# A change to a kernel

A Trainium2 kernel in Tile. Each change is traced through the code before it is run; then its result is given, and at the end why.

## The inputs

From the reference program:

~~~python
D_MODEL = 1024
BATCH = 1
SEQ = 512
DEPTH = 2
GRID_W = 64
CTX_LEN = 256
EPS = 1e-6
N_REC = (DEPTH + 1) // 2
N_ATT = DEPTH // 2
A_HEADS = 4
A_KEY = 128
A_VAL = D_MODEL // (2 * A_HEADS)
A_QK = A_HEADS * A_KEY
A_V = A_HEADS * A_VAL
B_HEADS = 4
B_VAL = D_MODEL // (2 * B_HEADS)
B_KEY = B_VAL // 2
B_QK = B_HEADS * B_KEY
B_V = B_HEADS * B_VAL
B_GATE_RANK = 16
GLA_GATE_NORM = 16.0
LA_CHUNK = 32
REC_WIDTHS = (A_QK, A_QK, A_QK, A_V, A_V, B_QK, B_QK, B_V, B_GATE_RANK, B_GATE_RANK, B_V)
REC_IN = sum(REC_WIDTHS)
REC_OUT = A_V + B_V
C_HEAD_DIM = 64
C_HEADS = D_MODEL // C_HEAD_DIM
C_KV_HEADS = 4
C_Q = C_HEADS * C_HEAD_DIM
C_KV = C_KV_HEADS * C_HEAD_DIM
WINDOW = 128
ATT_BLOCK = 128
ROPE_BASE = 10000.0
FFN_HIDDEN = -(-(8 * D_MODEL) // (3 * 256)) * 256
kernel_name = 'hybrid_hgrn2_gla_swa_dit_block'
_drawn_inputs = setup_inputs
def setup_inputs(seed: int = 0) -> dict:
    key = jax.random.key(seed)
    ks = jax.random.split(key, 19)
    def nrm(k, shape, fan_in, gain=1.0):
        return jax.random.normal(k, shape, jnp.float32) * (gain * fan_in ** -0.5)
    return {
        'x': jax.random.normal(ks[0], (BATCH, SEQ, D_MODEL), jnp.float32),
        'c': jax.random.normal(ks[1], (BATCH, D_MODEL), jnp.float32),
        'ctx': jax.random.normal(ks[2], (BATCH, CTX_LEN, D_MODEL), jnp.float32),
        'c_ctx': jax.random.normal(ks[3], (D_MODEL,), jnp.float32),
        'ada_w': nrm(ks[4], (DEPTH, D_MODEL, 6 * D_MODEL), D_MODEL, 0.5),
        'ada_b': 0.02 * jax.random.normal(ks[5], (DEPTH, 6 * D_MODEL), jnp.float32),
        'norm_g': 1.0 + 0.05 * jax.random.normal(ks[6], (DEPTH, 4, D_MODEL), jnp.float32),
        'rec_w_in': nrm(ks[7], (N_REC, D_MODEL, REC_IN), D_MODEL),
        'rec_w_out': nrm(ks[8], (N_REC, REC_OUT, D_MODEL), REC_OUT),
        'rec_lb_logits': 0.5 * jax.random.normal(ks[9], (N_REC + 1, 2, A_QK), jnp.float32),
        'rec_w_g2': nrm(ks[10], (N_REC, 2, B_GATE_RANK, B_QK), B_GATE_RANK),
        'rec_b_g2': 0.1 * jax.random.normal(ks[11], (N_REC, 2, B_QK), jnp.float32),
        'rec_gn_a': 1.0 + 0.05 * jax.random.normal(ks[12], (N_REC, A_VAL), jnp.float32),
        'rec_gn_b': 1.0 + 0.05 * jax.random.normal(ks[13], (N_REC, B_VAL), jnp.float32),
        'att_w_qkv': nrm(ks[14], (N_ATT, D_MODEL, C_Q + 2 * C_KV), D_MODEL),
        'att_w_o': nrm(ks[15], (N_ATT, C_Q, D_MODEL), C_Q),
        'att_sink': 0.5 * jax.random.normal(ks[16], (N_ATT, C_HEADS), jnp.float32),
        'ffn_w_in': nrm(ks[17], (DEPTH, D_MODEL, 2 * FFN_HIDDEN), D_MODEL),
        'ffn_w_out': nrm(ks[18], (DEPTH, FFN_HIDDEN, D_MODEL), FFN_HIDDEN),
    }
def setup_inputs(seed=0):
    import zlib
    import numpy as np
    out = dict(_drawn_inputs(seed))
    spreads = {}
    factors = {'rec_lb_logits': 6.447,
     'rec_b_g2': 5.602,
     'rec_gn_a': 5.418,
     'rec_gn_b': 5.057,
     'att_sink': 8.0}
    for name, (base, spread) in spreads.items():
        noise = np.random.default_rng([zlib.crc32(name.encode()), seed]).standard_normal(out[name].shape)
        drawn = base * np.exp(spread * noise) if base else spread * noise
        out[name] = __import__('jax').numpy.asarray(drawn.astype(out[name].dtype))
    for name, factor in factors.items():
        out[name] = (out[name] * factor).astype(out[name].dtype)
    return out
~~~

## The kernel

This version passes the check below. Parts that the changes do not touch are left out, as marked.

~~~python
from contextlib import ExitStack
import numpy as np
import concourse.bass as bass
import concourse.tile as tile
from concourse import mybir
from concourse._compat import with_exitstack
from concourse.tile_scheduler_rust import get_on_chip_tiles_read_by_instruction as tiles_read
from concourse.tile_scheduler_rust import get_on_chip_tiles_written_by_instruction as tiles_written
F32 = mybir.dt.float32
F32R = mybir.dt.float32r
U8 = mybir.dt.uint8
AF = mybir.ActivationFunctionType
# ... lines 13 to 15 left out
P = 128
KD = 8
NT_L, NT_C = 512, 256
CH = 64
HID = 22
# ... lines 21 to 37 left out
def block_kernel(ctx, tc, plan, xT, cT, vecs, w2, cst, atm, rope, ada, rec_a, rec_v, rec_g, rec_o, qk_w, v_w, wo_w, ff_in, ff_out, out):
    nc = tc.nc
    mm = nc.tensor.matmul
    base = ctx.enter_context(tc.tile_pool(name="base", bufs=1))
    wp = ctx.enter_context(tc.tile_pool(name="wp", bufs=1))
    up = ctx.enter_context(tc.tile_pool(name="up", bufs=1))
    state = {"pools": [], "n": 0}
    def uid(s):
        state["n"] += 1
        return f"{s}{state['n']}"
# ... lines 48 to 50 left out
    def ut(shape, dt=F32, name="u"):
        return slot(up, "u", shape, dt, name)
    hpool = {}
    def ht(shape, name):
        if hpool.get("n", 0) > 0:
            hpool["n"] -= 1
            return slot(hpool["p"], "h", shape, F32R, name)
        return ut(shape, F32R, name=name)
    NH2 = SLOTS["h"]
    HS = (slice(0, 256), slice(256, 512))
    SPL = 6
    DV, DY = True, False
    WB = 3
    WS = 2
# ... lines 65 to 81 left out
    SL, SC = Stream("l", NT_L), Stream("c", NT_C)
# ... lines 83 to 91 left out
    cfg = {"hi": "p", "lo": "d", "n": 0, "pri": 0, "evp": 150, "ll": False}
    def wload(src, n):
        with ExitStack() as es:
            if cfg["pri"]:
                es.enter_context(tc.high_priority(offset=cfg["pri"]))
            raw = wp.tile([P, 1024], F32, name=uid("raw"), tag="raw", bufs=WB + 1)
            nc.sync.dma_start(out=raw[:, :n], in_=src)
            hi = wp.tile([P, 1024], F32R, name=uid("whi"), tag="whi", bufs=WB)
            lo = wp.tile([P, 1024], F32R, name=uid("wlo"), tag="wlo", bufs=WB)
            q = cfg["n"]
            cfg["n"] += 1
            if cfg["hi"][q % len(cfg["hi"])] == "p":
                nc.gpsimd.tensor_scalar(hi[:, :n], raw[:, :n], 1.0, 0.0, ALU.mult, ALU.add)
            else:
                nc.scalar.copy(hi[:, :n], raw[:, :n])
            (nc.gpsimd if cfg["lo"][q % len(cfg["lo"])] == "p" else nc.vector).tensor_sub(
                lo[:, :n], raw[:, :n], hi[:, :n].bitcast(F32))
        return hi, lo
    def whold(src, n=1024):
        out_ = []
        with ExitStack() as es:
            if cfg["pri"]:
                es.enter_context(tc.high_priority(offset=cfg["pri"]))
            raw = wp.tile([P, 1024], F32, name=uid("raw"), tag="raw", bufs=WB + 1)
            nc.sync.dma_start(out=raw[:, :n], in_=src)
            for i in range(0, n, 512):
                w = min(512, n - i)
                c = slice(i, i + w)
                hi, lo = ht([P, 512], "kwh")[:, :w], ht([P, 512], "kwl")[:, :w]
# ... lines 121 to 126 left out
                (nc.gpsimd if cfg["lo"][q % len(cfg["lo"])] == "p" else nc.vector).tensor_sub(lo, raw[:, c], hi.bitcast(F32))
                out_.append((hi, lo))
        return out_
    def wparts(src, n, key, hold):
        if hold is None:
            return [wload(src, n) + (n // 128,)]
        if key not in hold:
            hold[key] = [(hi, lo, min(4, (n - 512 * i) // 128)) for i, (hi, lo) in enumerate(whold(src, n))]
        return hold[key]
    def gemm_a(ps, wparts, ahi, alo, st, sl=slice(None)):
        acc3(ps, wparts, [(ch(ahi, st, k)[:, sl], ch(alo, st, k)[:, sl]) for k in range(sum(w[2] for w in wparts))])
    def acc3(ps_, wparts, act):
        ws = [(hi[:, j * 128 : (j + 1) * 128], lo[:, j * 128 : (j + 1) * 128]) for hi, lo, nk in wparts for j in range(nk)]
        q = []
        for (wh, wl), (ah, al) in zip(ws, act):
            q += [(wh, ah), (wl, ah)] if cfg["ll"] else [(wh, ah), (wh, al), (wl, ah)]
        if cfg["ll"]:
            q += [(wh, al) for (wh, _), (_, al) in zip(ws, act)]
        for i, (a, b) in enumerate(q):
            mm(ps_, a, b, start=(i == 0), stop=(i == len(q) - 1))
    def gemm_b(ps, whalves, ahi, alo, st, tt):
        t = slice(tt * 128, (tt + 1) * 128)
        kp = KD // len(whalves)
        for k in range(KD):
            hi, lo = whalves[k // kp]
# ... lines 152 to 159 left out
    def ps(tag, shape=(P, 512)):
        c = PC[tag]
        if c in SLOTS:
            return slot(pmm, c, list(shape), F32, "ps_" + tag)
        return pmm.tile(list(shape), F32, name=uid("ps_" + tag), tag=tag, bufs=PB[tag])
# ... lines 165 to 174 left out
    def psg():
        t = rr["tags"][rr["i"] % len(rr["tags"])]
        rr["i"] += 1
        return ps(t)
# ... lines 179 to 183 left out
    def ada_gen(l, parts, dst, hfs=(0, 1)):
# ... lines 185 to 192 left out
        for i, (part, hf) in enumerate(prods):
            for q in range(4):
                for j in range(2):
                    raw = arx[0]()
# ... lines 197 to 209 left out
        for i, (part, hf) in enumerate(prods):
# ... lines 211 to 218 left out
        for hf in [slice(4 * h, 4 * h + 4) for h in hfs]:
# ... lines 220 to 225 left out
    class Acc:
        def __init__(self, st, dve=False):
# ... lines 228 to 233 left out
        def add(self, src, sl, sv=None, own=False):
# ... lines 235 to 257 left out
    def rstd_bc(acc, sl):
        st = acc.st
        n = (sl.stop - sl.start) // P
        with ExitStack() as es:
            if 0:
                es.enter_context(tc.high_priority(offset=0))
            pst = ps("tr")
            for i in range(n):
                t0 = sl.start + i * 128
                src = [t[:, r, t0 : t0 + 128] for t, s_ in zip(acc.t, acc.seen) for r in range(st.r) if (t0, r) in s_]
                src += [t[:, r, t0 - a.start : t0 - a.start + 128] for t, a in acc.extra if a.start <= t0 < a.stop
                        for r in range(t.shape[1])]
                for q, v in enumerate(src):
                    mm(pst[:, i : i + 1], v, ones, start=(q == 0), stop=(q == len(src) - 1))
            sd = sm(4, "sd")
            nc.scalar.activation(sd[:, :n], pst[:, :n], AF.Sqrt, bias=epsc, scale=1.0 / 1024.0)
            rs = sm(4, "rs")
            nc.vector.reciprocal(rs[:, :n], sd[:, :n])
            bc = ps("tr")
            for i in range(n):
                mm(bc[:, i * 128 : (i + 1) * 128], rs[:, i : i + 1].to_broadcast([P, P]), ident, start=True, stop=True)
        return bc[:, : n * P].unsqueeze(1).to_broadcast([P, st.r, n * P])
# ... lines 280 to 282 left out
    def full(st):
        return slice(0, st.nt)
    def sumsq(tiles, st):
        a = Acc(st)
        for t in tiles:
            a.add(t, full(st))
        return a
    def norm_mod(tiles, acc, G, sh, j, u, sl, st=None):
        if acc is not None:
            st = acc.st
            bc = rstd_bc(acc, sl)
            yield
        late = []
        key = uid("nm") if 1 else None
        def low(i, t):
            if acc is None and 0:
                follow(key, nc.vector.tensor_sub(u[1][i][:, :, sl], t, u[0][i][:, :, sl].bitcast(F32)))
                return
            for r in range(st.r):
                k = i * st.r + r
                follow(key, nc.vector.scalar_tensor_tensor(u[1][i][:, r, sl], t[:, r, :], sh[:, j, k : k + 1],
                                                           u[0][i][:, r, sl].bitcast(F32), ALU.add, ALU.subtract))
        for i in range(st.ntile):
            t = ut([P, st.r, st.nt], name="nt")[:, :, sl] if acc is not None else tiles[i][:, :, sl]
            for r in range(st.r):
                k = i * st.r + r
                g_ = G[:, j, k : k + 1]
                if acc is not None:
                    follow(key, nc.vector.scalar_tensor_tensor(t[:, r, :], tiles[i][:, r, sl], g_, bc[:, r, :],
                                                               ALU.mult, ALU.mult))
                elif 0:
                    nc.scalar.activation(t[:, r, :], t[:, r, :], AF.Identity, bias=sh[:, j, k : k + 1], scale=g_)
                    continue
                else:
                    follow(key, nc.vector.tensor_scalar(t[:, r, :], t[:, r, :], g_, None, ALU.mult))
                nc.scalar.activation(u[0][i][:, r, sl], t[:, r, :], AF.Identity, bias=sh[:, j, k : k + 1])
            if acc is None and 0:
                nc.scalar.copy(u[0][i][:, :, sl], t)
            late.append((i, t))
            if len(late) > 1:
                low(*late.pop(0))
            yield
        for v_ in late:
            low(*v_)
        yield
    def residual(tiles, ys, yacc, gg, j, xacc, sl, pat=""):
        st = yacc.st
        bc = rstd_bc(yacc, sl)
        key = uid("res") if 1 else None
        yield
        for i in range(st.ntile):
            y = ys[i][:, :, sl]
            p_ = pat and pat[i] == "p"
            if p_:
                for r in range(st.r):
                    k = i * st.r + r
                    follow(key, nc.vector.scalar_tensor_tensor(y[:, r, :], y[:, r, :], gg[:, j, k : k + 1], bc[:, r, :],
                                                               ALU.mult, ALU.mult))
                follow(key, nc.gpsimd.tensor_add(tiles[i][:, :, sl], tiles[i][:, :, sl], y))
            else:
                follow(key, nc.vector.tensor_mul(y, y, bc))
            for r in range(0 if p_ else st.r):
                k = i * st.r + r
                follow(key, nc.vector.scalar_tensor_tensor(tiles[i][:, r, sl], y[:, r, :], gg[:, j, k : k + 1],
                                                    tiles[i][:, r, sl], ALU.mult, ALU.add))
            if xacc is not None:
                xacc.add(tiles[i][:, :, sl], sl, None, i >= st.ntile - 0)
            yield
    def new_u(st, alloc=None):
        return tuple([(alloc or ut)([P, st.r, st.nt], F32R, name="u" + n_) for _ in range(st.ntile)] for n_ in "hl")
    def evac_y(st, m, p_, ys, yacc, sl):
        with tc.high_priority(offset=cfg["evp"]):
            nc.scalar.copy(ch(ys, st, m)[:, sl], p_)
            yacc.add(p_, sl, m % st.r, m >= KD - 0)
    def new_ys(st, name="y"):
        return [ut([P, st.r, st.nt], name=name) for _ in range(st.ntile)]
    def proj_out(st, src, nparts, a, ys, yacc, ms, sl):
        n = sl.stop - sl.start
        for m in ms:
            parts = []
            for q in range(nparts):
                s_, w = src(m, q)
                hi, lo = wload(s_, w)
                parts.append((hi, lo, w // 128))
            p_ = psg()[:, :n]
            gemm_a(p_, parts, a[0], a[1], st, sl)
            evac_y(st, m, p_, ys, yacc, sl)
# ... lines 370 to 383 stand in the diff
            s = ut([P, st.nt], name="fs")[:, :n]
            with tc.high_priority(offset=cfg["evp"]):
                nc.scalar.activation(s, pg[0], AF.Silu)
                nc.vector.tensor_mul(s, s, pg[1])
# ... lines 388 to 536 stand in the diff
        for m in ms:
            parts = []
            for a in range(0, nk, 8):
                b = min(nk, a + 8)
                parts += wparts(ff_out[l, m, :, (k0 + a) * 128 : (k0 + b) * 128], (b - a) * 128, (m, a),
                                hold if m in keep else None)
            p_ = psg()[:, :n]
            gemm_a(p_, parts, h[0], h[1], SL, sl)
            y = ys[m][:, 0, sl]
            with tc.high_priority(offset=150):
                if first:
                    nc.scalar.copy(y, p_)
                else:
                    nc.vector.tensor_add(y, y, p_)
                if last:
                    yacc.add(y, sl, 0, m >= KD - 0)
            yield
    def ffn_src(l):
        def src(m, q):
            a, b = (0, 1024, 2048, 2816)[q : q + 2]
            return ff_out[l, m, :, a:b], b - a
        return src
    def ffn_out(st, l, h, ys, yacc, ms, sl):
        return proj_out(st, ffn_src(l), 3, h, ys, yacc, ms, sl)
# ... lines 561 to 567 stand in the diff
                pass
    def seq(*gens):
        for g in gens:
            yield from g
    def call(f):
        f()
        yield
    def merge(main, side, ratio):
        acc = 0.0
        for _ in main:
            acc += ratio
            while acc >= 1.0:
                acc -= 1.0
                next(side, None)
            yield
        yield from side
    lbm, lb, oml = (base.tile([P, 8], F32, name=n) for n in ("lbm", "lb", "oml"))
    e0, e1 = base.tile([P, 8], F32, name="lbe0"), base.tile([P, 8], F32, name="lbe1")
    nc.vector.tensor_max(lbm, vec("lb0"), vec("lb1"))
    nc.vector.tensor_sub(e0, vec("lb0"), lbm)
    nc.vector.tensor_sub(e1, vec("lb1"), lbm)
    nc.scalar.activation(e0, e0, AF.Exp)
    nc.scalar.activation(e1, e1, AF.Exp)
    nc.vector.tensor_add(e1, e0, e1)
    nc.vector.reciprocal(e1, e1)
    nc.vector.tensor_mul(lb, e0, e1)
    nc.vector.tensor_scalar(oml, lb, -1.0, 1.0, ALU.mult, ALU.add)
    V0 = ExitStack()
    gp = V0.enter_context(tc.tile_pool(name="gp", bufs=1))
    nx = [NX]
    def xt(shape, dt, name):
        if nx[0] > 0:
            nx[0] -= 1
            return gp.tile(shape, dt, name=uid(name), tag="ux", bufs=NX)
        return ut(shape, dt, name=name)
    FC, FL = full(SC), full(SL)
    ada0 = {}
    G1 = None
    uc = new_u(SC)
    if 0:
        arx[0] = lambda: gp.tile([P, 512], F32, name=uid("ar"), tag="ux", bufs=NX)
    ul = new_u(SL, xt)
    xl0, xl0n = [], []
    def pre_lat():
        xl0.extend(load_x(SL, xT))
        a_ = sumsq(xl0, SL)
        yield
        if 1:
            bc = rstd_bc(a_, FL)
            for i in range(SL.ntile):
                t = ut([P, 1, 512], name="nt")
                nc.vector.tensor_mul(t, xl0[i], bc)
                xl0n.append(t)
                yield
        else:
            xl0n.append(a_)
    XE = 0
    adat[0] = "mm"
# ... lines 626 to 629 left out
    bc0 = rstd_bc(xca, FC)
# ... lines 631 to 635 left out
    if 1:
        drain(ada_gen(0, (1, 0), ada0, (0,)))
        G1 = scale_vec(ada0[1], ng(0, 0), True, None, (0,))
        if XE == 1:
            drain(pre_lat())
        adat[0] = "mm"
        drain(ada_gen(0, (1, 0), ada0, (1,)))
        scale_vec(ada0[1], ng(0, 0), True, G1, (1,))
    else:
        if XE == 1:
            drain(pre_lat())
        drain(ada_gen(0, (1, 0), ada0))
        G1 = scale_vec(ada0[1], ng(0, 0), True)
# ... lines 649 to 655 left out
    drain(norm_mod(xcn, None, G1, ada0[0], 1, uc, FC, st=SC))
# ... lines 657 to 672 left out
    H = (slice(0, 64), slice(64, 128))
# ... lines 674 to 677 left out
    def proj_one(st, idx, u):
        hi, lo = wload(rec_a[idx], 1024)
        p_ = psg()[:, : st.nt]
# ... lines 681 to 700 left out
        for st in (SC, SL):
# ... lines 702 to 741 left out
        for hf in range(2):
# ... lines 743 to 753 left out
        p_ = proj_one(st, 16, u)
        with tc.high_priority(offset=cfg["evp"]):
# ... lines 756 to 828 left out
    def kv_of(kT, v, c):
        kv = ps("kv")
        lo = 64 * (c % 2)
# ... lines 832 to 845 left out
        return gp.tile([P, 4, CH], F32, name=uid("T"), tag="T", bufs=6)
# ... lines 847 to 857 left out
        nc.scalar.activation(ss, ss, AF.Sqrt, bias=epsc, scale=1.0 / 128.0)
# ... lines 859 to 861 left out
    def gla_a(st):
# ... lines 863 to 867 left out
        T = [None] * npair
        ob = [None] * npair
        ss = base.tile([P, npair, 4], F32, name=uid("oss"), tag=f"oss{st.name}", bufs=2)
        for d in (1, 0):
# ... lines 872 to 905 left out
            R = carry.get(("A", d), (None,))[0]
            for tt in range(npair) if d == 0 else range(npair - 1, -1, -1):
# ... lines 908 to 916 left out
                for s in (0, 1) if d == 0 else (1, 0):
# ... lines 918 to 921 left out
                    if not (is_l and c == (n - 1 if d == 0 else 0)):
                        kv3 = kv_of(kT, f.vA, c)
                        R = ut([P, 4, 128], name="R")
# ... lines 925 to 964 left out
    def gla_b_feat(st):
# ... lines 966 to 1005 left out
        f0, f1 = H
# ... lines 1007 to 1018 left out
    def gla_b(st):
# ... lines 1020 to 1023 left out
        f0, f1 = H
# ... lines 1025 to 1048 left out
        for tt in range(npair):
            T = [new_t(), new_t()]
# ... lines 1051 to 1053 left out
            for c in (2 * tt, 2 * tt + 1):
# ... lines 1055 to 1058 left out
                else:
                    s_ = ut([P, 4, 128], name="SBf")
# ... lines 1061 to 1085 left out
    def gate_y(st, g, y):
# ... lines 1087 to 1093 left out
        for tt in range(st.ntok):
# ... lines 1095 to 1100 left out
            for h in range(4):
                hs, ts_ = slice(h * 128, (h + 1) * 128), slice(tt * 128, (tt + 1) * 128)
                yh, yl = ch(y[0], st, g * 4 + h)[:, ts_], ch(y[1], st, g * 4 + h)[:, ts_]
                nc.scalar.copy(yh, tr[:, hs])
                nc.vector.tensor_sub(yl, tr[:, hs], yh.bitcast(F32))
            yield
    def rec_out(st, y, ys, yacc):
        gn = vec("gn")
        for m in range(KD):
            raw = wp.tile([P, 1024], F32, name=uid("raw"), tag="raw", bufs=WB + 1)
            nc.sync.dma_start(out=raw, in_=rec_o[m])
            hi = wp.tile([P, 1024], F32R, name=uid("whi"), tag="whi", bufs=WB)
            lo = wp.tile([P, 1024], F32R, name=uid("wlo"), tag="wlo", bufs=WB)
            for g in range(2):
                s = slice(g * 512, (g + 1) * 512)
                nc.scalar.mul(hi[:, s], raw[:, s], gn[:, g : g + 1])
                nc.vector.scalar_tensor_tensor(lo[:, s], raw[:, s], gn[:, g : g + 1], hi[:, s].bitcast(F32),
                                               ALU.mult, ALU.subtract)
            p_ = psg()[:, : st.nt]
            gemm_a(p_, [(hi, lo, KD)], y[0], y[1], st)
# ... lines 1121 to 1123 left out
    rr["tags"] = ["mm", "mm", "kv", "kv", "kv"]
    def setpri(v):
        cfg["pri"] = v
# ... lines 1127 to 1130 left out
    def late(f):
        yield from f()
    cfg["pri"] = 0
    SH = 0
    zside = iter(())
    if SH:
# ... lines 1137 to 1139 left out
        drain(seq(ga, rec_v_group(SC, 0, uc)))
    else:
        rest = iter(())
        ga = rec_group_a(SC, uc)
        for i in range(6):
            cfg["pri"] = 0 if i < 4 else 0
            next(ga)
        cfg["pri"] = 200
        drain(merge(seq(ga, rec_v_group(SC, 0, uc)), norm_lat0(), 0.7))
    rr["tags"] = ["mm"]
    engines("rb")
    rr["tags"] = ['mm']
    drain(merge(seq(rest, rec_group_b(SC, uc), rec_v_group(SC, 1, uc), rec_group_g(SC, uc)), seq(gla_a(SC), gla_b_feat(SC)), 2.8))
    engines("la")
    adat[0] = 'kv'
    rr["tags"] = ['mm', 'mm', 'kv']
    ycs, yoc, yac = new_u(SC), new_ys(SC), Acc(SC)
    drain(merge(merge(seq(rec_v_group(SL, 0, ul)) if SH else seq(rec_group_a(SL, ul), rec_v_group(SL, 0, ul)), ada_gen(0, (2, 4, 3, 5), ada0), 1.8),
                seq(gla_b(SC), gate_y(SC, 0, ycs), gate_y(SC, 1, ycs), rec_out(SC, ycs, yoc, yac)), 2.0))
    gg1 = scale_vec(ada0[2], ng(0, 1), False)
    G2 = scale_vec(ada0[4], ng(0, 2), True)
    gg2 = scale_vec(ada0[5], ng(0, 3), False)
    uc2 = new_u(SC)
    def ctx_mid():
        nonlocal xc
        xc = load_x(SC, cT)
        xa = Acc(SC, DV)
        yield from residual(xc, yoc, yac, gg1, 1, xa, FC, {'ln1': 'pppppppp', 'lw1': 'dpdpdpdp', 'lw0': 'pdddpddd', 'la0': 'dpdpdpdd', 'la1': 'dpdpdpdd', 'ln0': 'dddpdddp', 'cm': 'pdddpddd', 'lm': 'dddpdddp'}.get("cm", ""))
        yield from norm_mod(xc, xa, G2, ada0[3], 1, uc2, FC)
    ada1 = {}
    side = {"a": lambda: seq(gla_a(SL), gla_b_feat(SL), ctx_mid()),
            "b": lambda: seq(gla_a(SL), ctx_mid(), gla_b_feat(SL)),
            "c": lambda: seq(merge(gla_a(SL), ctx_mid(), 0.3), gla_b_feat(SL)),
            "d": lambda: seq(ctx_mid(), gla_a(SL), gla_b_feat(SL))}["c"]()
    engines("lb")
    rr["tags"] = ['mm']
    main_ = seq(rec_group_b(SL, ul), rec_v_group(SL, 1, ul), rec_group_g(SL, ul))
    if 0 == 0:
        drain(merge(main_, side, 3.6))
    else:
        drain(merge(merge(main_, side, 3.6), ada_gen(1, (0, 1, 2, 3, 4, 5)[:0], ada1), 1.5))
    yls, yol, yal = new_u(SL), new_ys(SL), Acc(SL)
    hc = new_h(SC)
    engines("ci")
    rr["tags"] = ["mm", "mm", "kv"]
    drain(merge(ffn_in(SC, 0, uc2, hc, range(HID), FC), seq(gla_b(SL), gate_y(SL, 0, yls), gate_y(SL, 1, yls)), 0.8))
    engines("ro")
    drain(rec_out(SL, yls, yol, yal))
    V0.close()
# ... lines 1189 to 1203 stand in the diff
    xca = Acc(SC, DV)
    adat[0] = "o"
    GA = 13
    hl0 = new_h(SL, GA)
    side = seq(residual(xc, yc2, ya2, gg2, 1, xca, FC, {'ln1': 'pppppppp', 'lw1': 'dpdpdpdp', 'lw0': 'pdddpddd', 'la0': 'dpdpdpdd', 'la1': 'dpdpdpdd', 'ln0': 'dddpdddp', 'cm': 'pdddpddd', 'lm': 'dddpdddp'}.get("c2", "")), ada_gen(1, tuple([0, 1, 2, 3, 4]), ada1))
# ... lines 1209 to 1218 stand in the diff
    drain(merge(lat_ffn0(), side, 0.7))
    G1 = scale_vec(ada1[1], ng(1, 0), True)
    uc3 = new_u(SC)
    hold_o = {}
    po = lambda ms, sl: out_part(0, hl0, GA, HID - GA, yl2, yla2, ms, sl, False, True, hold_o, [5, 6])
    engines("lo")
    drain(merge(po(range(SPL), FL), norm_mod(xc, xca, G1, ada1[0], 1, uc3, FC), 1.0))
    KVW = {}
    def kv_weights():
        for idx in (8, 9):
            KVW[idx] = whold(qk_w[idx])
            yield
        KVW["v"] = []
        for q in range(2):
            KVW["v"] += whold(v_w[q])
            yield
    engines("kw")
    hpool["n"] = NH2
    kp = 2
    if kp == 0:
        drain(kv_weights(), po(range(SPL, KD), HS[0]))
    elif kp == 1:
        drain(po(range(SPL, KD), HS[0]), kv_weights())
    elif kp == 2:
        drain(merge(po(range(SPL, KD), HS[0]), kv_weights(), 1.5))
    engines("lo2")
    xla = Acc(SL, DV)
    u3 = new_u(SL)
    def lat_next(h):
        yield from residual(xl, yl2, yla2, gg2, 0, xla, HS[h], {'ln1': 'pppppppp', 'lw1': 'dpdpdpdp', 'lw0': 'pdddpddd', 'la0': 'dpdpdpdd', 'la1': 'dpdpdpdd', 'ln0': 'dddpdddp', 'cm': 'pdddpddd', 'lm': 'dddpdddp'}.get("ln%d" % h, ""))
        yield from norm_mod(xl, xla, G1, ada1[0], 0, u3, HS[h])
    if "kv" == "po0":
        drain(ada_gen(1, tuple([]), ada1))
    drain(merge(po(range(SPL, KD), HS[1]), lat_next(0), 6.0))
    if "kv" == "po":
        drain(ada_gen(1, tuple([]), ada1))
# ... lines 1255 to 1262 left out
    def kcols(t, kv, c0, n):
        if c0 < 256:
            return (KCH, KCL)[t][kv // 2][:, kv % 2, c0 : c0 + n]
        return (KLH, KLL)[t][kv][:, c0 - 256 : c0 - 256 + n]
    swap = [i ^ 1 for i in range(32)]
    def k_stack(src, m, c0, n):
        for h in range(2):
            kv = 2 * m + h
            a = src[64 * h : 64 * h + 64, :n]
            own, oth = slice(64 * h, 64 * h + 64), slice(64 - 64 * h, 128 - 64 * h)
            kh, kl = kcols(0, kv, c0, n), kcols(1, kv, c0, n)
            nc.scalar.copy(kh[own], a)
            nc.scalar.copy(kh[oth], a)
# ... lines 1276 to 1286 left out
    def qk_proj(idx, u, st, sl):
        w = [(hi, lo, 4) for hi, lo in KVW[idx]] if idx in KVW else [wload(qk_w[idx], 1024) + (KD,)]
        p_ = psg()[:, : sl.stop - sl.start]
        gemm_a(p_, w, u[0], u[1], st, sl)
        return p_
    def v_proj(st, u, tts, t0):
        for tt in tts:
            p_ = psg()[:, :256]
            gemm_b(p_, KVW["v"], u[0], u[1], st, tt)
            nc.scalar.copy(VT[t0 + tt], p_)
            yield
    def kv_ctx():
        for m in range(2):
            p_ = qk_proj(8 + m, uc3, SC, FC)
            kc = ut([P, 256], name="kc")
            nc.scalar.copy(kc, p_)
            k_stack(kc, m, 0, 256)
            yield
        yield from v_proj(SC, uc3, range(2), 0)
    def kv_lat(h):
        for m in range(2):
            y = roped(qk_proj(8 + m, u3, SL, HS[h]), HS[h])
# ... lines 1309 to 1324 left out
    drain(merge(seq(kv_ctx(), kv_lat(0)) if 1 else seq(kv_lat(0), kv_ctx()), lat_next(1), 2.5))
    adat[0] = "o"
    if "kv" == "kv":
        drain(ada_gen(1, tuple([]), ada1))
# ... lines 1329 to 1336 left out
    def att(b, kv):
# ... lines 1338 to 1350 left out
        nk = 128 * len(ktiles)
        mx = [sm(4, "mx") for _ in banks]
        Ps = []
        for g in range(4):
            q = QS[kv * 4 + g][:, b * 128 : (b + 1) * 128]
            pt_ = ap_.tile([P, 640], F32, name=uid("P"), tag="P", bufs=NP)
            p0 = 0
            for bi, bk in enumerate(banks):
                sc = ps("kv")
                o0 = 0
                for c0, w in bk:
                    mm(sc[:, o0 : o0 + w], q, kcols(0, kv, c0, w), start=True, stop=False)
                    mm(sc[:, o0 : o0 + w], q, kcols(1, kv, c0, w), start=False, stop=True)
                    o0 += w
                nc.vector.tensor_tensor_reduce(pt_[:, p0 : p0 + o0], sc[:, :o0], am[bi], 1.0, -3.0e38,
                                               ALU.add, ALU.max, mx[bi][:, g : g + 1])
                p0 += o0
            Ps.append(pt_)
            yield
        sk = vec("sink", kv * 4, kv * 4 + 4)
# ... lines 1371 to 1375 left out
        nc.vector.tensor_scalar(nm, mx, -1.0, None, ALU.mult)
        for g in range(4):
            nc.scalar.activation(Ps[g][:, :nk], Ps[g][:, :nk], AF.Exp, bias=nm[:, g : g + 1],
# ... lines 1379 to 1384 left out
        for g in range(4):
            e_ = "pppp"[g]
            if e_ == "a":
                nc.scalar.mul(Ps[g][:, :nk], Ps[g][:, :nk], rd[:, g : g + 1])
            else:
                (nc.gpsimd if e_ == "p" else nc.vector).tensor_scalar(Ps[g][:, :nk], Ps[g][:, :nk], rd[:, g : g + 1], 0.0, ALU.mult, ALU.add)
        yield "a"
        o = ps("o")
        for j, kt in enumerate(ktiles):
            tr = ps("tr")
# ... lines 1395 to 1399 left out
            else:
                nc.scalar.copy(t_, tr)
            for i in range(2):
                mm(o[64 * i : 64 * i + 64, :256], VT[kt][:, kv * 64 : kv * 64 + 64], t_[:, 256 * i : 256 * i + 256],
                   start=(j == 0), stop=(j == len(ktiles) - 1))
            yield
        cs = slice((b % 2) * 128, (b % 2) * 128 + 128)
        o3 = o[:, :256].rearrange("p (g t) -> p g t", g=2)
        oh = OT[b // 2][0][kv][:, :, cs]
        nc.scalar.copy(oh, o3)
        nc.vector.tensor_sub(OT[b // 2][1][kv][:, :, cs], o3, oh.bitcast(F32))
        yield
    def piped(units, depth):
        live = []
        for u_ in units:
            g_ = att(*u_)
            for t in g_:
                yield
                if t == "a":
                    break
            live.append(g_)
            if len(live) > depth:
                yield from live.pop(0)
        yield from seq(*live)
    AD = 0
    rr["tags"] = ["mm"]
    if "kv" == "q":
        drain(ada_gen(1, tuple([]), ada1))
    engines("at")
    drain(merge(piped([(b, kv) for kv in (0, 1) for b in (0, 1)], AD), q_lat(range(4, 8)), 0.09))
    drain(piped([(b, kv) for kv in (2, 3) for b in (0, 1)], AD))
    yw, ywa, xla1 = new_ys(SL), Acc(SL, DY), Acc(SL, DV)
    hold_w = {}
    def wo(h):
        for m in range(KD):
            p_ = psg()[:, :256]
# ... lines 1436 to 1448 stand in the diff
    engines("wo")
    drain(merge(wo(1), lat_next2(0), 2.5))
    adat[0] = 'o'
    drain(ada_gen(1, tuple([5]), ada1))
    gg2b = scale_vec(ada1[5], ng(1, 3), False)
    P1.close()
    rr["tags"] = ["mm", "mm", "kv", "kv", "kv"]
    H3 = ctx.enter_context(tc.tile_pool(name="h2b", bufs=1))
    hpool["p"], hpool["n"] = H3, NH2
    GB = 13
    hl1 = new_h(SL, GB)
# ... lines 1460 to 1472 stand in the diff
    pf = lambda ms, sl: out_part(1, hl2, GB, HID - GB, yf, yfa, ms, sl, False, True, hold_p, [])
    engines("fo")
    SPT = 5
    drain(pf(range(SPT), FL), pf(range(SPT, KD), HS[0]))
    def last(h):
        for i, _ in enumerate(residual(xl, yf, yfa, gg2b, 0, None, HS[h], {'ln1': 'pppppppp', 'lw1': 'dpdpdpdp', 'lw0': 'pdddpddd', 'la0': 'dpdpdpdd', 'la1': 'dpdpdpdd', 'ln0': 'dddpdddp', 'cm': 'pdddpddd', 'lm': 'dddpdddp'}.get("la%d" % h, ""))):
            if i > 0:
                nc.sync.dma_start(out=out[:, i - 1, HS[h]], in_=xl[i - 1][:, 0, HS[h]])
            yield
    drain(merge(pf(range(SPT, KD), HS[1]), last(0), 3.0))
    drain(last(1))
_OUT_SHAPE = (P, KD, NT_L)
def _layout(inp):
    f = lambda n: np.ascontiguousarray(np.asarray(inp[n], dtype=np.float32))
    cols = lambda v: v.reshape(-1, P).T
    A = {}
    A["xT"] = f("x")[0].T.reshape(KD, P, NT_L).transpose(1, 0, 2)
    A["cT"] = f("ctx")[0].T.reshape(KD, P, NT_C).transpose(1, 0, 2)
    v = np.zeros((P, VEC_W), np.float32)
    def put(n, a):
        v[:, VEC[n][0] : VEC[n][1]] = a
    put("c", np.stack([cols(f("c")[0]), cols(f("c_ctx"))], axis=2).reshape(P, 16))
    put("adab", np.concatenate([cols(f("ada_b")[l]) for l in range(2)], axis=1))
    put("ng", cols(f("norm_g").reshape(-1)))
    lbl = f("rec_lb_logits")
    put("lb0", cols(lbl[0].reshape(-1)))
    put("lb1", cols(lbl[1].reshape(-1)))
    bg = f("rec_b_g2")[0].reshape(2, 4, 64)
    put("bg2", bg.transpose(0, 2, 1).reshape(P, 4))
    put("gn", np.stack([f("rec_gn_a")[0], f("rec_gn_b")[0]], axis=1))
    put("sink", np.broadcast_to(f("att_sink")[0][None, :], (P, 16)))
    A["vecs"] = v
    w2 = np.zeros((32, 4, 2, 64), np.float32)
    g2 = f("rec_w_g2")[0].reshape(2, 16, 4, 64)
    w2[0:16, :, 0] = g2[0]
# ... lines 1508 to 1519 left out
    L = np.where(kj >= qi, 0.0, -1e30)
    R = np.where(kj <= qi, 0.0, -1e30)
    z = np.zeros((P, P))
    A["atm"] = np.concatenate([z, z, L, z, R, z, z, z, R], axis=1).astype(np.float32)
    t = np.arange(NT_L)
    half = 32
    inv = (10000.0 ** (-np.arange(0, half, 2, dtype=np.float32) / half)).astype(np.float32)
    ang = np.concatenate([(t // 64)[:, None].astype(np.float32) * inv, (t % 64)[:, None].astype(np.float32) * inv], axis=-1)
    cs, sn = np.cos(ang).T, np.sin(ang).T
# ... lines 1529 to 1542 left out
    half_k = lambda s: np.stack([np.stack([kxm(w[q * 512 : (q + 1) * 512, s + hf * 256 : s + hf * 256 + 256])
                                           for q in range(2)]) for hf in range(2)])
# ... lines 1545 to 1551 left out
    wo = f("att_w_o")[0].reshape(4, 2, 2, 64, 1024).transpose(0, 2, 1, 3, 4).reshape(1024, 1024)
    A["wo_w"] = mt(wo)
    fi = f("ffn_w_in")
    A["ff_in"] = np.stack([np.stack([mt(fi[l][:, :2816]), mt(fi[l][:, 2816:])], axis=1) for l in range(2)])
# ... lines 1556 to 1558 left out
_INS = ["xT", "cT", "vecs", "w2", "cst", "atm", "rope", "ada", "rec_a", "rec_v", "rec_g", "rec_o", "qk_w", "v_w",
        "wo_w", "ff_in", "ff_out"]
# ... lines 1561 to 1569 left out
        for i, (name, tiles) in enumerate(uses):
# ... lines 1571 to 1598 left out
def kernel(**inputs):
# ... lines 1600 to 1603 left out
    def program(plan, trace_only=False):
        nc = _bacc.Bacc("TRN2", target_bir_lowering=False, num_devices=1)
        args = [nc.dram_tensor(f"in_{n}_dram", arr[n].shape, mybir.dt.from_np(arr[n].dtype), kind="ExternalInput").ap()
                for n in _INS]
        args.append(nc.dram_tensor("out_0_dram", _OUT_SHAPE, F32, kind="ExternalOutput").ap())
# ... lines 1609 to 1635 left out
~~~

## The check

Each version is built for the chip and then run in the instruction-level simulator with its race detector on. The run must end, and the outputs must be finite and agree with the reference within bounds. A version can fail by a data race, a semaphore race, a deadlock, NaN or inf, wrong values, a read of memory that it has not written, or a refusal by the build. The simulator fills memory that was never written with NaN and refuses most reads of bytes that still belong to an earlier tile. Tile gives a tile its slot at its first write; tiles of one tag take their slots in the order in which the code first writes them, while other ready work may be reordered; a deadlock over slots is found when the kernel is built.

## Change 1, to the kernel above

~~~diff
--- before.py
+++ after.py
@@ -370,14 +370,14 @@
             yield
     def new_h(st, n=HID):
         return tuple([ht([P, st.r, st.nt], name="h" + n_) for _ in range(n // st.r)] for n_ in "hl")
-    def ffn_in(st, l, u, h, ms, sl, m0=0):
+    def ffn_in(st, l, u, h, ms, sl, m0=0, hold=None, keep=()):
         n = sl.stop - sl.start
         for m in ms:
             pg = []
             for q in range(2):
-                hi, lo = wload(ff_in[l, m, q], 1024)
+                w = wparts(ff_in[l, m, q], 1024, (m, q), hold if (m, q) in keep else None)
                 p_ = psg()[:, :n]
-                gemm_a(p_, [(hi, lo, KD)], u[0], u[1], st, sl)
+                gemm_a(p_, w, u[0], u[1], st, sl)
                 pg.append(p_)
                 if q == 0:
                     yield
@@ -388,149 +388,6 @@
             hh = ch(h[0], st, m - m0)[:, sl]
             nc.scalar.copy(hh, s)
             nc.vector.tensor_sub(ch(h[1], st, m - m0)[:, sl], s, hh.bitcast(F32))
-            yield
-    SCH = (("s2", "11", 0, 0), ("s5", "22", 0, 1), ("A22", "c", 1, 0), ("A11", "b", 1, 1), ("s1", "a", 3, 0), ("s7", "e", 2, 0),
-           ("s6", "d", 2, 1))
-    def split(src, w):
-        hi = wp.tile([P, 1024], F32R, name=uid("whi"), tag="whi", bufs=WB)
-        lo = wp.tile([P, 1024], F32R, name=uid("wlo"), tag="wlo", bufs=WB)
-        if 'a' == "a":
-            nc.scalar.copy(hi[:, :w], src)
-        else:
-            nc.gpsimd.tensor_scalar(hi[:, :w], src, 1.0, 0.0, ALU.mult, ALU.add)
-        nc.vector.tensor_sub(lo[:, :w], src, hi[:, :w].bitcast(F32))
-        return hi, lo
-    def str_weights(src1, src2, w):
-        with tc.high_priority(offset=200):
-            raw = []
-            for s_ in (src1, src2):
-                r = wp.tile([P, 1024], F32, name=uid("raw"), tag="raw", bufs=WB + 1)
-                nc.sync.dma_start(out=r[:, : 2 * w], in_=s_)
-                raw.append(r)
-            g, u_ = raw
-            L, R, B = slice(0, w), slice(w, 2 * w), slice(0, 2 * w)
-            ws = hpool["p"].tile([P, 1024], F32, name=uid("ws"), tag="ws", bufs=WS)
-            e = {"p": nc.gpsimd, "d": nc.vector}
-            en = [e[c] for c in "pppdp"]
-            en[0].tensor_sub(ws[:, R], u_[:, L], g[:, L])
-            en[1].tensor_add(u_[:, L], u_[:, L], u_[:, R])
-            en[2].tensor_add(ws[:, L], g[:, L], g[:, R])
-            W = {}
-            def put(hl, *names):
-                for i, n_ in enumerate(names):
-                    W[n_] = tuple(t[:, i * w : (i + 1) * w] for t in hl)
-            put(split(u_[:, B], 2 * w), "s2", "A22")
-            put(split(ws[:, B], 2 * w), "s5", "s6")
-            en[3].tensor_sub(g[:, R], g[:, R], u_[:, R])
-            put(split(g[:, B], 2 * w), "A11", "s7")
-            en[4].tensor_add(g[:, L], g[:, L], u_[:, R])
-            put(split(g[:, L], w), "s1")
-        return W
-    def str_unit(W, B, nk):
-        T = [None] * 4
-        o = ut([P, 2, 256], name="so")
-        x = ut([P, 2, 256], name="sx")
-        y = ut([P, 2, 256], name="sy")
-        for w, b, t, c in SCH:
-            if T[t] is None:
-                T[t] = ps("mm" if t == 3 else "kv").rearrange("p (c n) -> p c n", c=2)
-            acc3(T[t][:, c, :], [W[w] + (nk,)], B[b])
-            yield
-            with tc.high_priority(offset=cfg["evp"]):
-                if w == "s5":
-                    nc.scalar.copy(y, T[0])
-                elif w == "A11":
-                    nc.vector.tensor_add(o, T[1], y)
-                    for i in range(2):
-                        nc.vector.tensor_sub(x[:, i, :], T[1][:, i, :], y[:, 1 - i, :])
-                elif w == "s1":
-                    m1 = ut([P, 256], name="m1")
-                    nc.scalar.copy(m1, T[3][:, 0, :])
-                elif w == "s6":
-                    nc.vector.tensor_add(y, T[2], m1.unsqueeze(1).to_broadcast([P, 2, 256]))
-        (nc.gpsimd if "p" == "p" else nc.vector).tensor_add(y, y, x)
-        return o, y
-    def ffn_in_s(l, U, h, ms, m0=0):
-        for m in ms:
-            W = str_weights(ff_in[l, m, 0], ff_in[l, m, 1], 512)
-            o, y = yield from str_unit(W, U, 4)
-            nc.scalar.activation(o[:, 1, :], o[:, 1, :], AF.Silu)
-            nc.scalar.activation(y[:, 0, :], y[:, 0, :], AF.Silu)
-            f = ut([P, 2, 256], name="fs")
-            for i in range(2):
-                (nc.gpsimd if "pp"[i] == "p" else nc.vector).tensor_mul(f[:, i, :], y[:, i, :], o[:, i, :])
-            hh = h[0][m - m0]
-            f = f.rearrange("p c n -> p (c n)").unsqueeze(1)
-            nc.scalar.copy(hh, f)
-            nc.vector.tensor_sub(h[1][m - m0], f, hh.bitcast(F32))
-            yield
-    def str_operand(tiles, xacc, G, sh, j, U, conv):
-        F = [[None] * 4, [None] * 4]
-        def hl(c, i, src):
-            hi, lo = (ht([P, 2, 256], name="U" + n_) for n_ in "hl")
-            nc.scalar.copy(hi, src)
-            nc.vector.tensor_sub(lo, src, hi.bitcast(F32))
-            for r in range(2):
-                U[c][2 * i + r] = (hi[:, r, :], lo[:, r, :])
-        def comb(c, i, a, b, sub, eng):
-            t = ut([P, 2, 256], name="Us")
-            (eng.tensor_sub if sub else eng.tensor_add)(t, a, b)
-            hl(c, i, t)
-        def half(hf):
-            sl = HS[hf]
-            bc = rstd_bc(xacc, sl)
-            yield
-            for i in (0, 2, 1, 3):
-                t = F[hf][i] = ut([P, 2, 256], name="F")
-                for r in range(2):
-                    k = 2 * i + r
-                    nc.vector.scalar_tensor_tensor(t[:, r, :], tiles[k][:, 0, sl], G[:, j, k : k + 1], bc[:, 0, :],
-                                                   ALU.mult, ALU.mult)
-                    ts_ = 'a'
-                    if ts_ == "a":
-                        nc.scalar.activation(t[:, r, :], t[:, r, :], AF.Identity, bias=sh[:, j, k : k + 1])
-                    else:
-                        nc.vector.tensor_scalar(t[:, r, :], t[:, r, :], sh[:, j, k : k + 1], None, ALU.add)
-                c = f"{i // 2 + 1}{hf + 1}"
-                if c in ("11", "22") or conv:
-                    hl(c, i % 2, t)
-                yield
-                if hf == 0 and i > 1:
-                    comb("c", i - 2, F[0][i], F[0][i - 2], True, nc.gpsimd)
-                    yield
-            if hf == 0:
-                return
-            cn = 'pddp'
-            e = {"p": nc.gpsimd, "d": nc.vector}
-            for i in range(2):
-                (b11, b21), (b12, b22) = ((F[h_][i], F[h_][i + 2]) for h_ in range(2))
-                for q, (c, x, y, sub) in enumerate((("b", b12, b22, True), ("a", b11, b22, False), ("e", b21, b22, False),
-                                                    ("d", b11, b12, False))):
-                    comb(c, i, x, y, sub, e[cn[q]])
-                    yield
-        return half
-    def new_U():
-        return {c: [None] * 4 for c in ("11", "12", "21", "22", "a", "b", "c", "d", "e")}
-    def conv_u(U, hf):
-        return [U[f"1{hf + 1}"][k] for k in range(4)] + [U[f"2{hf + 1}"][k] for k in range(4)]
-    def gemm_c(ps_, parts, uc_):
-        acc3(ps_, parts, uc_)
-    def ffn_in_c(l, U, h, ms, hf, hold, keep):
-        sl = HS[hf]
-        for m in ms:
-            pg = []
-            for q in range(2):
-                p_ = psg()[:, :256]
-                gemm_c(p_, wparts(ff_in[l, m, q], 1024, (m, q), hold if (m, q) in keep else None), conv_u(U, hf))
-                pg.append(p_)
-                yield
-            s_ = ut([P, 256], name="fs")
-            with tc.high_priority(offset=cfg["evp"]):
-                nc.scalar.activation(s_, pg[0], AF.Silu)
-                nc.vector.tensor_mul(s_, s_, pg[1])
-            hh = h[0][m][:, 0, sl]
-            nc.scalar.copy(hh, s_)
-            nc.vector.tensor_sub(h[1][m][:, 0, sl], s_, hh.bitcast(F32))
             yield
     def out_part(l, h, k0, nk, ys, yacc, ms, sl, first, last, hold=None, keep=()):
         n = sl.stop - sl.start
@@ -561,7 +418,7 @@
     def engines(ph):
         cfg["pri"] = {}.get(ph, 200)
         cfg["ll"] = ph in []
-        cfg["hi"], cfg["lo"] = {'co': ['a', 'ddp'], 'rb': ['p', 'ddp'], 'ci': ['a', 'd'], 'kv': ['a', 'ddp'], 'wo': ['pa', 'd'], 'l0': ['pa', 'd'], 'lo2': ['p', 'dp'], 'kw': ['a', 'd']}.get(ph, ("p", "d"))
+        cfg["hi"], cfg["lo"] = {'co': ['a', 'ddp'], 'rb': ['p', 'ddp'], 'ci': ['a', 'd'], 'kv': ['a', 'ddp'], 'wo': ['pa', 'd'], 'l0': ['a', 'd'], 'f1': ['a', 'd'], 'lo2': ['p', 'dp'], 'kw': ['a', 'd']}.get(ph, ("p", "d"))
     def drain(*gens):
         for g in gens:
             for _ in g:
@@ -1189,15 +1046,15 @@
     H2 = ExitStack()
     hpool["p"], hpool["n"] = H2.enter_context(tc.tile_pool(name="h2", bufs=1)), NH2
     yc2, ya2 = new_ys(SC), Acc(SC)
-    U2 = new_U()
+    u2 = []
     xl = None
     xla = Acc(SL, DV)
     def lat_mid():
         nonlocal xl
         xl = load_x(SL, xT)
         yield from residual(xl, yol, yal, gg1, 0, xla, FL, {'ln1': 'pppppppp', 'lw1': 'dpdpdpdp', 'lw0': 'pdddpddd', 'la0': 'dpdpdpdd', 'la1': 'dpdpdpdd', 'ln0': 'dddpdddp', 'cm': 'pdddpddd', 'lm': 'dddpdddp'}.get("lm", ""))
-        half = str_operand(xl, xla, G2, ada0[3], 0, U2, False)
-        yield from seq(half(0), half(1))
+        u2.extend(new_u(SL))
+        yield from norm_mod(xl, xla, G2, ada0[3], 0, u2, FL)
     engines("co")
     drain(merge(ffn_out(SC, 0, hc, yc2, ya2, range(KD), FC), lat_mid(), 3.8))
     rr["tags"] = ["mm", "mm", "kv", "kv", "kv"]
@@ -1209,10 +1066,10 @@
     yl2, yla2 = new_ys(SL), Acc(SL, DY)
     def lat_ffn0():
         nonlocal hl0
-        yield from ffn_in_s(0, U2, hl0, range(GA))
+        yield from ffn_in(SL, 0, u2, hl0, range(GA), FL)
         yield from out_part(0, hl0, 0, GA, yl2, yla2, range(KD), FL, True, False)
         hl0 = new_h(SL, HID - GA)
-        yield from ffn_in_s(0, U2, hl0, range(GA, HID), GA)
+        yield from ffn_in(SL, 0, u2, hl0, range(GA, HID), FL, GA)
         if 7 & 1:
             preload_sqrt()
     engines("l0")
@@ -1436,13 +1293,14 @@
             gemm_a(p_, wparts(wo_w[m], 1024, m, hold_w if m in [0, 1] else None), OT[h][0], OT[h][1], SC)
             evac_y(SL, m, p_, yw, ywa, HS[h])
             yield
-    U4 = new_U()
+    u4 = []
     gg1 = scale_vec(ada1[2], ng(1, 1), False)
     G2 = scale_vec(ada1[4], ng(1, 2), True)
-    half4 = str_operand(xl, xla1, G2, ada1[3], 0, U4, True)
     def lat_next2(h):
         yield from residual(xl, yw, ywa, gg1, 0, xla1, HS[h], {'ln1': 'pppppppp', 'lw1': 'dpdpdpdp', 'lw0': 'pdddpddd', 'la0': 'dpdpdpdd', 'la1': 'dpdpdpdd', 'ln0': 'dddpdddp', 'cm': 'pdddpddd', 'lm': 'dddpdddp'}.get("lw%d" % h, ""))
-        yield from half4(h)
+        if not u4:
+            u4.extend(new_u(SL))
+        yield from norm_mod(xl, xla1, G2, ada1[3], 0, u4, HS[h])
     drain(merge(piped([(b, kv) for kv in range(4) for b in (2, 3)], AD), wo(0), 0.09))
     if 7 & 4:
         preload_sqrt()
@@ -1460,13 +1318,13 @@
     N0 = 5
     engines("f1")
     hold_f = {}
-    kf = [tuple(v) for v in [[0, 0], [0, 1]]]
-    drain(merge(seq(ffn_in_c(1, U4, hl1, range(N0), 0, hold_f, kf), ffn_in_c(1, U4, hl1, range(N0), 1, hold_f, kf)),
-                lat_next2(1), 1.1))
+    kf = [(m, q) for m in range(2) for q in range(2)]
+    drain(merge(seq(ffn_in(SL, 1, u4, hl1, range(N0), HS[0], 0, hold_f, kf),
+                    ffn_in(SL, 1, u4, hl1, range(N0), HS[1], 0, hold_f, kf)), lat_next2(1), 2.2))
     yf, yfa = new_ys(SL), Acc(SL, DY)
-    drain(ffn_in_s(1, U4, hl1, range(N0, GB)), out_part(1, hl1, 0, GB, yf, yfa, range(KD), FL, True, False))
+    drain(ffn_in(SL, 1, u4, hl1, range(N0, GB), FL), out_part(1, hl1, 0, GB, yf, yfa, range(KD), FL, True, False))
     hl2 = new_h(SL, HID - GB)
-    drain(ffn_in_s(1, U4, hl2, range(GB, HID), GB))
+    drain(ffn_in(SL, 1, u4, hl2, range(GB, HID), FL, GB))
     if 7 & 2:
         preload_sqrt()
     hold_p = {}
~~~

### Trace

1. Hunks in order.
- `ffn_in`: gains `hold`, `keep`; weights come through `wparts`; tags raw, whi, wlo, or `ht` tiles when held.
- Removal of the Strassen helpers (`split`, `str_weights`, `str_unit`, `ffn_in_s`, `str_operand`, `ffn_in_c`); tag `ws` goes, operands leave `ht`.
- `engines`: 'l0' hi becomes 'a'; 'f1' becomes ['a','d'].
- Layer 0: `u2 = []`, filled in `lat_mid` by `new_u(SL)` and `norm_mod(..., u2, FL)`; tag u.
- `lat_ffn0`: `ffn_in(SL, 0, u2, ...)` over FL, m0 = 0 and 13.
- Layer 1: `u4`, filled per half by `norm_mod(..., u4, HS[h])` in `lat_next2`.
- Layer 1 FFN: `kf` holds four weights, ratio 2.2, later calls over FL.

2. The unheld path. `wparts` with `hold` None returns `[wload(src, n) + (n // 128,)]`, which is `[(hi, lo, 8)]` for n = 1024, the same as the old `(hi, lo, KD)`. The context call `ffn_in(SC, 0, uc2, hc, range(HID), FC)` is unchanged in effect. The held path returns two parts with nk = 4, and `gemm_a` sums them to 8 chunks.

3. Does the weight layout fit a plain product? `A["ff_in"]` stacks `mt(fi[l][:, :2816])` and `mt(fi[l][:, 2816:])`, so q = 0 and q = 1 are the two halves. Both the context call and the old `ffn_in_c` read `ff_in[l, m, q]` this way and apply Silu to `pg[0]`. No Strassen arrangement sits in the host layout.

4. Shapes. `xl[i - 1][:, 0, HS[h]]` and `ut([P, 1, 512])` give SL r = 1, ntile = 8, nt = 512. With FL, `psg()[:, :512]` is 512 fp32, one bank; the Trainium skill, PSUM — Partial Sum Buffer, caps one matmul output at that. `acc3` issues 24 matmuls with `start=(i == 0)` only on the first. `new_h(SL, 13)` gives 13 tiles: m − m0 runs 0..12, then with m0 = 13, m = 13..21 gives 0..8 into 9 tiles. In layer 1, `range(N0, GB)` with m0 = 0 writes 5..12 of hl1, and the halves write 0..4. All indices stay in range.

5. Engines. 'a' selects `nc.scalar.copy(hi[:, :n], raw[:, :n])` into an F32R tile, SBUF to SBUF, as phase 'ci' does; 'd' selects `nc.vector.tensor_sub`. `norm_mod` reads `bc` from PSUM on VectorE with one PSUM tensor input; no GpSimd instruction meets PSUM.

6. Who writes `u2`? `lat_mid` runs as the side of `drain(merge(ffn_out(...), lat_mid(), 3.8))`, and `merge` ends with `yield from side`. Every `u[0][i]` and `u[1][i]` write over FL is traced before `lat_ffn0` starts. `rstd_bc(xla, FL)` has n = 4 and `sm(4, ...)`, the width `pre_lat` also uses. `u2.extend` of the tuple gives `u2[0]` the hi list and `u2[1]` the lo list.

7. `u4`, half 0. `drain(merge(wo(1), lat_next2(0), 2.5))` drains fully; `u4` is made once by `if not u4` and columns 0:256 of all 16 tiles are written.

8. `u4`, half 1: is it traced before main reads it? Steps needed by `lat_next2(1)`:
- `residual` yields once after `rstd_bc`, then 8 times: 9 steps.
- Step 10 runs `rstd_bc` in `norm_mod` up to its first yield.
- Steps 11 to 18 run i = 0..7. Each writes hi of tile i, and `low` lags by one: step 18 writes hi 7 and lo 6.
- Step 19 runs `for v_ in late: low(*v_)`, writing lo 7.

So 19 side steps are required.

9. Steps supplied. `ffn_in` yields at `if q == 0` and once at the end of each m (the trailing `yield` kept after the removed block): 2 per m, 10 for `range(5)` on HS[0]. `merge` adds 2.2 per yield: after 1 yield 2 steps, after 5 yields 11 (10 if rounding falls short), after 9 yields 19, after 10 yields 22 (at least 21). The first HS[1] product is traced on main's 11th resumption, after at least 21 ≥ 19 steps. Lo 7 of half 1 is therefore written before the first `gemm_a` reads `u4[..][:, 256:512]`. The HS[0] products read only columns 0:256, written in step 7.

10. PSUM slot cycles. With tags ["mm","mm","kv","kv","kv"], `pg[0]` stays live across the q == 0 yield until Silu, and `pg[1]` takes the next tag in turn. Two live tiles of mm need two buffers; `PB` and `PC` are left out, but the old `ffn_in_c` held the same pair under the same rotation. Silu and the multiply free both without waiting on a later PSUM tile. In 'l0' the side uses "tr" and `adat` "o", not mm or kv, so no tile is wanted by both streams.

11. Held weights. `kf` has 4 keys, each `whold` making 2 × (hi, lo) = 4 `ht` tiles: 16 tiles against 8 before. They are written in the HS[0] pass and found in `hold_f` in the HS[1] pass. `hpool["n"] = NH2` is reset before `hl1`, which takes 26; the overflow falls to `ut`. The H3 pool is entered on `ctx` and stays open.

12. Slot pressure on u, layer 1. Before, half 0 held 4 `F` tiles plus hl tiles for "11", "21", "c" (12 tiles). Half 1 added 4 `F`, 8 for "12", "22" and 16 for a, b, d, e: 36 operand tiles plus temporaries. Now `u4` is 16 tiles plus two or three `nt`; with 8 more held tiles that is 24 against 36. One shift: old `U4` tiles of half 0 came through `ht`, drawing on whatever h count remained before H3; now all come from `ut`.

13. Slot pressure on u, layer 0. Old `U2` took 28 tiles from `ht` first. Now `u2` takes 16 from `ut` and, if NH2 is at least 26, `hl0` takes its 26 from h. In phase 'co' the u tag carries the 16 long-lived tiles of `u2` but loses up to 8 `F` tiles and the `Us` tiles; in 'l0' the sum falls from 54 to 42. `slot`, `SLOTS` and the planning pass behind `plan` are left out, so the exact u peak in 'co' cannot be formed. No pool grows, and `ws` disappears.

14. Removed waits. The block held no semaphore code; all its orderings came from tile dependencies on tiles that vanish with it. `WS` is merely unused.

15. Weighing. The values are the plain hi/lo product already used for the context stream, indices are in range, and space does not grow. The riskiest new access is the HS[1] read of `u4`, closed by `lat_next2(1), 2.2`: 21 or more side steps against 19 needed. The open point is the u-slot peak in 'co' and 'wo', which the printed lines do not show to overflow. The forecast is a pass.

Verdict before the run: it passes the check (chance of passing: 77 in 100).

### Result

The version passed the check. It also gave the right result on a Trainium2 chip.

## Why change 1 passed

A near version read memory that it had not written, or went out of bounds:

~~~text
RuntimeError: Attempt to read data for sbuf tensor ul2613_13788 (id: 2047) accessed memory that's potentially conflicting with
  - pT2540_13416 (line 50, id: 1995)
~~~

From that version to this one:

~~~diff
--- before.py
+++ after.py
@@ -1321,5 +1321,5 @@
     kf = [(m, q) for m in range(2) for q in range(2)]
     drain(merge(seq(ffn_in(SL, 1, u4, hl1, range(N0), HS[0], 0, hold_f, kf),
-                    ffn_in(SL, 1, u4, hl1, range(N0), HS[1], 0, hold_f, kf)), lat_next2(1), 1.1))
+                    ffn_in(SL, 1, u4, hl1, range(N0), HS[1], 0, hold_f, kf)), lat_next2(1), 2.2))
     yf, yfa = new_ys(SL), Acc(SL, DY)
     drain(ffn_in(SL, 1, u4, hl1, range(N0, GB), FL), out_part(1, hl1, 0, GB, yf, yfa, range(KD), FL, True, False))
~~~

The tightest place is the read of `u4` columns 256:512 by `ffn_in(..., HS[1], ...)`. The rule comes from the code: `merge` interleaves the tracing, and a read is ordered only behind writes traced before it.

`lat_next2(1)` needs 19 steps: 9 in `residual`, 1 for `rstd_bc`, 8 for the tiles, and 1 for `for v_ in late: low(*v_)`. The HS[0] pass yields 10 times, twice for each of 5 values of m. The ratio in `lat_next2(1), 2.2` gives 22 steps (21 if rounding falls short), enough for all 19.

The near version's 1.1 gives at most 11 steps. By then hi of tile 0 at most is written, and no lo tile of half 1. The message names `ul2613_13788`, a lo tile of `new_u`, whose bytes still belong to `pT2540_13416`. The reader is not named. In the printed code only the `ffn_in` products read a lo tile of `u4`, which leaves an HS[1] `gemm_a` traced before the write: half 0 gave the tile its slot, and the upper columns were not yet written.

The starting kernel also used 1.1. There `ffn_in_c` yielded 3 times per m, so 15 yields gave 16 steps, and operands "12" and "22" needed 14.

The trace in hindsight. The forecast was right. Steps 8 and 9 decided it: 19 side steps needed, 22 supplied, and the near version's failure at 1.1 shows that this count was the real risk. One clause of step 14 is false: the removed block also read `xl` and wrote the `h` tiles, which do not vanish with it; Tile orders those accesses for the new code in the same way, so the verdict was not affected.

Several steps rested on left-out lines. Step 4 inferred r = 1 without `Stream`. Step 10 lacked `PB`, `PC` and the body of `ada_gen`, and leaned on the old `ffn_in_c`. Steps 12 and 13 lacked `slot` and `SLOTS`: "takes its 26 from h" assumes NH2 is at least 26, and "No pool grows" was a guess. The build and the run settle these doubts: the u, h and PSUM slots suffice without deadlock.

To carry over. When a change replaces the generators inside a `merge(main, side, ratio)` and main later reads what side writes, recount both yield counts. Main's yields before that read, times the ratio, must reach the side step that traces the last write, including a lagged one such as the final `low`.
